# A change to a kernel

A Trainium2 kernel in raw Bass. Each change is traced through the code before it is run; then its result is given, and at the end why.

## The inputs

From the reference program:

~~~python
D_MODEL = 1024
BATCH = 1
SEQ = 512
DEPTH = 2
MEM_LEN = 256
EPS = 1e-6
ATTN_HEADS = 4
ATTN_HEAD_DIM = 64
ATTN_WIDTH = ATTN_HEADS * ATTN_HEAD_DIM
DILATED_PATTERNS = ((128, 1), (512, 4), (2048, 16))
WINDOW_BLOCK = 128
ROPE_THETA = 500000.0
ROPE_DIM = ATTN_HEAD_DIM // 4
CONV_GROUPS = 4
CONV_WIDTH = D_MODEL // 4
CONV_K = 3
GDN_HEADS = 4
GDN_HEAD_DIM = 128
GDN_WIDTH = GDN_HEADS * GDN_HEAD_DIM
GDN_CONV_K = 4
GDN_CHUNK = 64
MIX_WIDTH = ATTN_WIDTH + CONV_WIDTH + GDN_WIDTH
IN_SPLITS = (ATTN_WIDTH, ATTN_WIDTH, ATTN_WIDTH,
             CONV_WIDTH, CONV_WIDTH, CONV_WIDTH,
             GDN_WIDTH, GDN_WIDTH, GDN_WIDTH, GDN_HEADS, GDN_HEADS, GDN_WIDTH)
IN_WIDTH = 3 * ATTN_WIDTH + 3 * CONV_WIDTH + 4 * GDN_WIDTH + 2 * GDN_HEADS
XATTN_HEADS = 4
XATTN_HEAD_DIM = D_MODEL // XATTN_HEADS
XATTN_WIDTH = XATTN_HEADS * XATTN_HEAD_DIM
FFN_HIDDEN = -(-8 * D_MODEL // (3 * 256)) * 256
GRID_W = 64
CTX_LEN = 256
HEAD_DIM = 64
ROPE_THETA_2 = 10000.0
def setup_inputs(seed=0):
    out = dict(first_inputs(seed))
    for name, value in second_inputs(seed + 1).items():
        if name != "x":
            out[name + "_2"] = value
    return out
def setup_inputs(seed=0):
    import zlib
    import numpy as np
    out = dict(_drawn_inputs(seed))
    spreads = {}
    factors = {'gdn_norm': 3.819,
     'norm_xattn_pre': 2.991,
     'norm_xattn_post': 2.98,
     'norm_ffn_pre': 2.729,
     'norm_ffn_post': 3.915,
     'ctx_2': 8.0,
     'c_ctx_2': 3.63,
     'mod_b_2': 8.0,
     'norm_g_2': 8.0,
     'a_q_gain_2': 8.0,
     'a_k_gain_2': 8.0,
     'b_sink_2': 8.0,
     'c_dw_b_2': 60.599,
     'c_ln_g_2': 32.172,
     'c_ln_b_2': 64.0,
     'd_rpb_2': 169.419}
    for name, (base, spread) in spreads.items():
        noise = np.random.default_rng([zlib.crc32(name.encode()), seed]).standard_normal(out[name].shape)
        drawn = base * np.exp(spread * noise) if base else spread * noise
        out[name] = __import__('jax').numpy.asarray(drawn.astype(out[name].dtype))
    for name, factor in factors.items():
        out[name] = (out[name] * factor).astype(out[name].dtype)
    return out
~~~

## The kernel

This version passes the check below. Parts that the changes do not touch are left out, as marked.

~~~python
import itertools
from contextlib import ExitStack
import numpy as np
import concourse.bass as bass
from concourse import mybir
P = 128
D = 1024
KC = D // P
S = 512
TT = S // P
M = 256
MT = M // P
# ... lines 13 to 30 left out
QG = 2 * P
# ... lines 32 to 82 left out
def packed_weights(inputs):
    blocks = []
    for name, l, c0, n in weight_chunks():
# ... lines 86 to 88 left out
        blocks.append(w.reshape(-1, P, P))
    blocks = np.concatenate(blocks)
    tiles = blocks.reshape(-1, KC, P, P).transpose(0, 2, 1, 3)
# ... lines 92 to 248 left out
        assert key not in self.jobs, key
# ... lines 250 to 273 left out
            self.mark(("bank_filled", *key), "w_used", self.tiles)
        return self.sem("w_used"), 1
def build(nc, dram, out, book):
# ... lines 277 to 289 left out
    with ctx:
# ... lines 291 to 336 left out
        with ExitStack() as u1:
            g_qkv = sb(u1, "g_qkv", [P, 12, S])
            g_gate = sb(u1, "g_gate", [P, GH, S])
            with ExitStack() as u1a:
# ... lines 341 to 344 left out
                s_buf = sb(u1a, "s_buf", [P, 6, S])
                p_t = sb(u1a, "p_t", [P, TT, S])
# ... lines 347 to 380 left out
        with ExitStack() as u4:
            cT = sb(u4, "cT", [P, KC, M])
            with ExitStack() as u5:
# ... lines 384 to 388 left out
                with ExitStack() as u5a:
                    e_s = sb(u5a, "e_s", [P, 6, S + M])
                    e_pt = sb(u5a, "e_pt", [P, 2, 6, QG])
# ... lines 392 to 394 left out
        with ExitStack() as u7:
            d_s = sb(u7, "d_s", [P, 6, S + M])
            d_pt = sb(u7, "d_pt", [P, 2, 6, QG])
# ... lines 398 to 412 left out
        def C(name, a=0, b=None):
            at, w = cc[name]
            return con[:, at + a:at + (w if b is None else b)]
# ... lines 416 to 453 left out
        blocks = [0]
# ... lines 455 to 459 left out
        def product_steps(pe, key, inputs, kc=KC, width=P, need=None):
            outs = [claim(pe, name, *key, hold=True) for name, _, _, _ in inputs]
            for k in range(kc):
                t, b = divmod(blocks[0], KC)
# ... lines 464 to 482 left out
                blocks[0] += 1
                if k == kc - 1:
                    for name, _, _, _ in inputs:
                        book.release(name, *key)
                        book.tiles_by[(name, *key)] = blocks[0] // KC
                yield
        def group_pe(pe, jobs, need, last=True, hold=False):
            first = blocks[0] // KC
# ... lines 491 to 507 left out
            if last:
                blocks[0] += KC * len(jobs)
        def group_steps(pe, jobs, order, need, hold=False):
            first = blocks[0] // KC
            outs = [claim(pe, name, *key, hold=True) for key, (name, _, _, _) in jobs]
            waited = set()
            for k, j in order:
# ... lines 515 to 526 left out
                if k == KC - 1:
# ... lines 528 to 531 left out
                    blocks[0] += KC
                yield
        def group_tiles_pe(pe, keys, inputs, need):
            first = blocks[0] // KC
# ... lines 536 to 554 left out
            blocks[0] += KC * len(keys)
        def pre_norm_act(act, key, gain, src, hi, n, sources, before_rms=(), after=None):
# ... lines 557 to 565 left out
        def squares_act(act, key, src, n, wait=None, after=None):
# ... lines 567 to 574 left out
        def rms_act(act, key, n, scale=1.0 / D):
# ... lines 576 to 581 left out
        def sum_squares_dve(dve, key, n, after=None, count=KC):
# ... lines 583 to 605 left out
        def pre_norm_dve(dve, key, gain, src, hi, lo, n, after=None):
# ... lines 607 to 612 left out
        def post_norm_act(act, key, y, after=None, rms=True):
# ... lines 614 to 657 left out
        def split_act(act, src, c, key, n=S, hi=None):
            act.activation((a_hi if hi is None else hi)[:, c, :n], src, ACT.Copy).then_inc(*done("hi", *key, c))
        def split_dve(dve, src, c, key, n=S, hi=None, lo=None):
            dve.wait_ge(*when("hi", *key, c))
            dve.tensor_tensor((a_lo if lo is None else lo)[:, c, :n], src,
                              (a_hi if hi is None else hi)[:, c, :n].bitcast(f32), ALU.subtract)\
# ... lines 664 to 674 left out
        def att_turn_pe(pe, key, u, unit, s):
            pe.wait_ge(*when("p", *key, u))
            c = 0
            for i, (k0, nk, _, _) in enumerate(unit["parts"]):
                b = claim(pe, "pt", *key, u, i)
                for j in range(nk // P):
                    mm = pe.transpose(b[:, P * j:P * j + P], s[:, u % s.shape[1], c:c + P], ident)
                    c += P
                mm.then_inc(*filled("pt", *key, u, i))
        def att_values_pe(pe, key, units, us, terms):
            for u in us:
                for i in range(len(units[u]["parts"])):
                    pe.wait_ge(*when("pt_in", *key, u, i))
            lanes = {units[u]["lane"]: units[u]["head"] for u in us}
            spans = {}
            for u in us:
                for k0, nk, _, _ in units[u]["parts"]:
                    for kt in range(k0 // P, (k0 + nk) // P):
                        q0 = units[u]["q0"]
                        lo, hi = spans.get(kt, (q0, q0))
                        spans[kt] = (min(lo, q0), max(hi, q0 + P))
            order = sorted(spans, key=lambda kt: spans[kt][0] - spans[kt][1])
            base = units[us[0]]["q0"]
            for o in range(len(terms[0][1](0, lanes[0]))):
                b = claim(pe, "o", *key, us[-1], o)
                for n, (kt, (pt, vt)) in enumerate(itertools.product(order, terms)):
                    lo, hi = spans[kt]
                    for lane, head_no in lanes.items():
                        v = vt(kt, head_no)[o]
                        rows = v.shape[-1]
                        mm = pe.matmul(b[rows * lane:rows * lane + rows, lo - base:hi - base], v,
                                       pt(lane, kt, kt + 1, lo - base, hi - base)[:, 0, :],
                                       start=n == 0, stop=n == len(order) * len(terms) - 1, skip_group_check=True)
                mm.then_inc(*filled("o", *key, us[-1], o))
        def group_end(units, u):
            return u == len(units) - 1 or units[u + 1]["group"] != units[u]["group"]
        def group_of(units, u):
            return [v for v in range(u + 1) if units[v]["group"] == units[u]["group"]]
# ... lines 713 to 719 stand in the diff
            steps = [list(range(u, u + lanes)) for u in range(0, len(units), lanes)]
            ahead = s.shape[1] // lanes - 1
            pending = None
            for i in range(len(steps) + ahead + 1):
                if at and i in at:
                    at[i]()
                for event in (need_at or {}).get(i, ()):
                    pe.wait_ge(*when(*event))
                if i < len(steps):
                    att_scores_pe(pe, key, steps[i], units)
                if fill:
                    for _ in range(blocks(i)):
                        next(fill, None)
                if last and i >= len(steps) + ahead - 1:
                    last[i - (len(steps) + ahead - 1)]()
                turns = [i - ahead] if 0 <= i - ahead < len(steps) else []
                if turn_first and i >= len(steps):
                    if i == len(steps):
                        for step in range(i - ahead, i - ahead + turn_first):
                            for v in steps[step]:
# ... lines 740 to 751 stand in the diff
                for _ in fill:
                    pass
        def att_col(u, i):
            return col[:, 16 + 8 * (u % 2) + i:17 + 8 * (u % 2) + i]
        def attention_dve(dve, key, units, s, before=None, between=None):
            ns = s.shape[1]
            def maxima(u):
                parts = units[u]["parts"]
                if u >= ns:
                    dve.wait_ge(*when("bank_filled", "pt", *key, u - ns, len(units[u - ns]["parts"]) - 1))
                c = 0
                for i, (k0, nk, _, mask) in enumerate(parts):
                    b = bank(dve, "s", *key, u, i)
                    m = C("zero").broadcast_to([P, nk]) if mask is None else mask
                    if i:
                        dve.wait_ge(*when("s_in", *key, u, i - 1))
                    first = units[u]["sink"] if units[u].get("sink") is not None else -3.0e38
                    dve.tensor_tensor_reduce(s[:, u % ns, c:c + nk], b[:, :nk], m, 1.0,
                                             att_col(u, i - 1) if i else first, ALU.add, ALU.max,
                                             att_col(u, i))\
                       .then_inc(*freed("s", *key, u, i, also=("s_in", *key, u, i)))
                    c += nk
                dve.wait_ge(*when("s_in", *key, u, len(parts) - 1))
                if u >= 2:
                    dve.wait_ge(*when("p", *key, u - 2))
                dve.tensor_scalar(att_col(u, 2), att_col(u, len(parts) - 1), -1.0, None, ALU.mult)\
                   .then_inc(*done("max", *key, u))
            def divide(u):
                n = sum(nk for _, nk, _, _ in units[u]["parts"])
                dve.wait_ge(*when("exp", *key, u))
                if units[u].get("sink") is not None:
                    dve.tensor_tensor(att_col(u, 3), att_col(u, 3), att_col(u, 5), ALU.add)\
                       .then_inc(*done("sum_sink", *key, u))
                    dve.wait_ge(*when("sum_sink", *key, u))
                dve.reciprocal(att_col(u, 4), att_col(u, 3)).then_inc(*done("rsum", *key, u))
                dve.wait_ge(*when("rsum", *key, u))
                dve.tensor_scalar(s[:, u % ns, :n], s[:, u % ns, :n], att_col(u, 4), None, ALU.mult)\
                   .then_inc(*done("p", *key, u))
            for u in range(len(units) + 1):
                if u < len(units):
                    if before:
                        before(u)
                    maxima(u)
                if u:
# ... lines 796 to 805 stand in the diff
                    act.wait_ge(*when("max", *key, u))
                    if units[u].get("sink") is not None:
                        act.activation(att_col(u, 5), units[u]["sink"], ACT.Exp, bias=att_col(u, 2))\
                           .then_inc(*done("exp_sink", *key, u))
                    act.activation(s[:, u % ns, :n], s[:, u % ns, :n], ACT.Exp, bias=att_col(u, 2),
# ... lines 811 to 816 stand in the diff
                v = u - ahead
                if 0 <= v < len(units):
                    unit = units[v]
                    for i, (k0, nk, _, _) in enumerate(unit["parts"]):
                        b = bank(act, "pt", *key, v, i)
                        base = units[group_of(units, v)[0]]["q0"]
                        q0 = unit["q0"] - base
                        act.activation(pt(unit["lane"], k0 // P, (k0 + nk) // P, q0, q0 + P),
                                       b[:, :nk].rearrange("p (k q) -> p k q", q=P), ACT.Copy)\
                           .then_inc(*(done("pt_hi", *key, v, i) if split
# ... lines 827 to 832 stand in the diff
            return lambda lane, k0, k1, q0, q1: buffer[:, lane, k0:k1, q0:q1]
        JOBS = [job for job in in_jobs() if job[0][:2] != "gg"]
        GDN = [n for n, _, _ in JOBS if n[:2] in ("gk", "gq", "gv")]
        def g_index(name):
            return 3 * int(name[2]) + {"gq": 0, "gk": 1, "gv": 2}[name[:2]]
        def conv_index(name):
            return int(name[2]) + {"gq": 0, "gk": 4, "gv": 8}[name[:2]]
        def att_units(l):
            units = []
            for c in range(AH // 2):
                for t in range(TT):
                    for lane in range(2):
                        lo = AD * lane
                        q = a_qk[lo:lo + AD, 2 * c, P * t:P * t + P]
                        k = a_qk[lo:lo + AD, 2 * c + 1, 0:P * (t + 1)]
                        units.append({"head": 2 * c + lane, "lane": lane, "group": (c, t // 2), "q0": P * t,
                                      "parts": [(0, P * (t + 1), [(q, k)], cmask[:, P * (TT - 1 - t):S])]})
            return units
        att_pt = pair_tiles(p_t[:, :, :].rearrange("p a b -> p (a b)").rearrange("p (l k q) -> p l k q", l=2, q=QG))
        def in_product_pe(pe, l):
            together = 0
            if l:
                together = 3
                group_pe(pe, [((l,), (name, a_hi, a_lo, S)) for name, _, _ in JOBS[:together]],
                         inputs_ready(("mix", l)))
            for i, (name, _, width) in enumerate(JOBS):
                if i < together:
                    continue
                steps = product_steps(pe, (l,), [(name, a_hi, a_lo, S)], width=width,
                                      need=inputs_ready(("mix", l)) if i == 0 else None)
                if name == "ak0":
                    l2_sums = l2_sums_pe(pe, l)
                for k, _ in enumerate(steps):
                    if name in ("ak0", "av0"):
# ... lines 867 to 961 left out
        def gate_steps(pe, l):
            for h in range(GH):
                yield from product_steps(pe, (l,), [(f"gg{h}", a_hi, a_lo, S)])
        GATE_BLOCKS = [2, 3, 3, 4, 3, 3, 4, 4, 3, 3]
        def gate_unit(h):
            ended = [i for i in range(len(GATE_BLOCKS)) if sum(GATE_BLOCKS[:i + 1]) >= KC * (h + 1)][0]
# ... lines 968 to 982 left out
        def att_between_act(act, l):
            units = att_units(l)
            after = len(units) + s_buf.shape[1] - lanes_of(units)
            def between(u):
# ... lines 987 to 992 left out
            return between
# ... lines 994 to 1018 left out
        def att_between_dve(dve, l):
            short = short_conv_steps(dve, l, 1)
            def between(u):
# ... lines 1022 to 1024 left out
            return between
# ... lines 1026 to 1052 left out
        def rope_att_dve(dve, l, i):
# ... lines 1054 to 1056 left out
            dve.tensor_tensor(s_buf[:, i % 2, :], b[:, :], rope_t[:, 1, :], ALU.mult)\
# ... lines 1058 to 1062 left out
            dve.tensor_tensor(a_qk[:, i, :], a_qk[:, i, :], s_buf[:, i % 2, :], ALU.add)\
# ... lines 1064 to 1069 left out
        def att_take_act(l):
            def take(act, u):
                c, half = att_units(l)[u]["group"]
                b = bank(act, "o", "att", l, u, 0)
                act.activation(tmp[:, c, QG * half:QG * half + QG], b[:, :QG], ACT.Copy)\
                   .then_inc(*freed("o", "att", l, u, 0, also=("att_out", l, c, half)))
            return take
# ... lines 1077 to 1099 left out
        def rstd_pe(pe, key, n, hold=False):
# ... lines 1101 to 1178 left out
        MIX_GROUP = 3
        MIX_ORDER = [(k, j) for half in (range(KC // 2), range(KC // 2, KC)) for j in range(MIX_GROUP) for k in half]
        def gdn_pe(pe, l):
# ... lines 1182 to 1240 left out
            fill = group_steps(pe, [(("mix_post", l, c), ("y", a_hi, a_lo, S)) for c in range(MIX_GROUP)],
                               MIX_ORDER, inputs_ready(("out", l)), hold=True)
            for n in range(TT):
                tok = slice(P * n, P * n + P)
                st = state[:, (n - 1) % 2, :]
                if n:
# ... lines 1247 to 1252 left out
                    next(fill)
# ... lines 1254 to 1262 left out
                next(fill)
# ... lines 1264 to 1279 left out
            next(fill)
            out_sums_pe(pe, l, TT - 1)
            next(fill)
            out_row_pe(pe, l, TT - 1)
            for _ in fill:
# ... lines 1285 to 1444 left out
        def gdn_dve(dve, l):
# ... lines 1446 to 1453 left out
            def products(n):
# ... lines 1455 to 1464 left out
                op.then_inc(*done("blocks", l, n))
                dve.wait_ge(*when("blocks", l, n))
# ... lines 1467 to 1842 left out
        def even_units():
            units = []
            for x in range(2):
                for c in range(CC):
                    for t in range(TT + MT):
                        for lane in range(2):
                            h, lo = 2 * c + lane, AD * lane
                            qt = e_q[lo:lo + AD, CC * x + c, P * t:P * t + P]
                            k = e_kd[lo:lo + AD, 2 * x + h // 4, :]
                            parts = [(S, M, [(qt, k[:, CTX])], None)]
                            if t < TT:
                                a, z = (0, TT) if x == 0 else (max(0, t - 1), min(TT, t + 2))
                                mask = bmask[:, P * (a - t + 1):P * (z - t + 1)] if x else None
                                parts.insert(0, (P * a, P * (z - a), [(qt, k[:, P * a:P * z])], mask))
                            units.append({"head": QH * x + h, "lane": lane, "group": (CC * x + c, t // 2), "q0": P * t,
                                          "sink": G("sink", h) if x else None, "parts": parts})
            return units
        def even_values(kt, h):
            x, g = h // QH, (h % QH) // 4
            return [e_vt[:, kt, P * x + AD * g:P * x + AD * g + AD]]
        def even_take(units):
            def take(act, u):
                c, third = units[u]["group"]
                b = bank(act, "o", "even", u, 0)
                act.activation(e_q[:, c, QG * third:QG * third + QG], b[:, :QG], ACT.Copy)\
                   .then_inc(*freed("o", "even", u, 0, also=("e_out", c, third)))
            return take
# ... lines 1870 to 1885 left out
        def even_gate_take_act(act, u):
            c = even_gate_ended(u)
            if c is not None:
# ... lines 1889 to 1895 left out
        def even_gate_high_act(act, u):
            c = even_gate_ended(u)
            if c is not None and c < KC - 1:
# ... lines 1899 to 1904 left out
        def even_gate_split_dve(dve, u):
            c = even_gate_ended(u - 1)
            if c is not None:
# ... lines 1908 to 2018 left out
        def odd_gate_steps(pe):
            for name in ODD_GATE:
                yield from product_steps(pe, (1,), both(name)[:1])
# ... lines 2022 to 2193 left out
        def odd_units():
            units = []
            for c in range(CC):
                for t in range(TT):
                    for lane in range(2):
                        h, lo = 2 * c + lane, AD * lane
                        q = d_q[lo:lo + AD, c, P * t:P * t + P]
                        at = GW * (NROW - 1 - 2 * t)
                        units.append({"head": h, "lane": lane, "group": (c, t // 2), "q0": P * t,
                                      "parts": [(0, S, [(q, d_k[lo:lo + AD, c, LAT])], bias_of(h)[:, at:at + S]),
                                                (S, M, [(q, d_k[lo:lo + AD, c, CTX])], None)]})
            return units
# ... lines 2206 to 2218 left out
        def odd_take(act, u):
            c, half = u // (2 * TT), u // TT % 2
            b = bank(act, "o", "odd", u, 0)
            act.activation(d_q[:, c, QG * half:QG * half + QG], b[:, :QG], ACT.Copy)\
               .then_inc(*freed("o", "odd", u, 0, also=("d_out", c, half)))
            if half and c + 2 < CC:
                act.wait_ge(*when("s_in", "odd", u, 0))
# ... lines 2226 to 2239 left out
                    load_bias(act, h)
            if u == ODD_LAST:
                for c in range(2):
                    conformer_silu_act(act, c)
                    odd_silu_act(act, c)
            if u == ODD_LAST + 4:
                for c in range(1, CC):
                    odd_high_act(act, c)
                odd_silu_act(act, CC)
        def odd_out_act(act):
            for c in range(CC, KC):
                if c + 1 < KC:
                    odd_silu_act(act, c + 1)
                odd_high_act(act, c)
        def odd_out_dve(dve):
            def gated(c):
                dve.wait_ge(*(when("c_silu", c) if c < CC else when("d_out", c - CC, 1)))
                dve.wait_ge(*when("odd_gate", c))
                dve.tensor_tensor(odd_value(c), odd_value(c), odd_gate(c), ALU.mult).then_inc(*done("odd_gated", c))
            def low(c):
                split_dve(dve, odd_value(c), c, ("d_mix",), hi=b_hi, lo=b_lo)
            for c in range(2):
                gated(c)
            low(0)
            for c in range(2, CC):
                gated(c)
            for c in range(1, CC):
                low(c)
            lo_after(dve, f"{ODD_GATE[2 * CC - 1]}/lat", 1)
            for c in range(CC, KC):
                gated(c)
                if c > CC:
                    low(c - 1)
            low(KC - 1)
# ... lines 2274 to 2280 stand in the diff
            even_out_pe(pe)
            warm_pe(pe, 2, "m2", 1)
            ssq_pe(pe, ("m2", 1, "lat"), S)
            ctx_ssq_pe(pe, 1)
            warm_pe(pe, 1, "m2_rstd", 1)
            rstd_pe(pe, ("m2", 1, "lat"), S)
            ctx_rstd_pe(pe, 1)
            warm_pe(pe, 1, "odd_in")
            odd_in_pe(pe)
# ... lines 2290 to 2296 stand in the diff
                             VAR_STEPS[1] + 1: lambda: book.release("c_var")})
            group_tiles_pe(pe, [(1, 0), (1, 1)], [("d_y", b_hi, b_lo, S)], inputs_ready(("d_mix",)))
            for c in range(2, KC):
                product(pe, (1, c), [("d_y", b_hi, b_lo, S)])
            warm_pe(pe, 1, "final_sq")
            last_ssq_pe(pe, ("final",))
            warm_pe(pe, 1, "final")
            rstd_pe(pe, ("final",), S)
        def second_act(act):
            act.wait_ge(*when("bank_filled", "y", "f_post", DEPTH - 1, KC - 1))
            act.dma_start(cT[:, :, :], dram["ctxT"]).then_inc(*loaded("c_in2"))
            act.dma_start(rope_t[:, :, :], dram["axial"]).then_inc(*loaded("axial"))
# ... lines 2309 to 2315 stand in the diff
            load_sqrt_act(act)
            odd_squares_act(act)
            rms_act(act, ("m2", 1, "lat"), S)
            ctx_rms_act(act, 1)
            hi_after(act, "e_y/lat", 0, KC - 1)
            mod_high_act(act, 1, PARTS[0])
            mod_high_act(act, 1, PARTS[1], 0, 2)
            for name, *_ in OJ[:2]:
# ... lines 2324 to 2330 stand in the diff
            odd_out_act(act)
            load_sqrt_act(act)
            for c in range(KC):
                hi_after(act, "d_y", 1, min(c, KC - 1 - SPLIT))
                act.wait_ge(*when("h3", c))
                if c >= 2:
                    act.wait_ge(*when("sq_added", "final", c - 2))
                act.activation(sq[:, c % 2, :], hT[:, c, :], ACT.Square).then_inc(*done("sq", "final", c))
            rms_act(act, ("final",), S)
            for c in range(KC):
                act.wait_ge(*when("out_ready", c))
                act.dma_start(out[:, c, :], hT[:, c, :]).then_inc(*loaded("out", c))
            act.wait_ge(*when("out", KC - 1))
        def second_dve(dve):
            even_begin_dve(dve, tmp)
            even_prep_dve(dve)
            dve.wait_ge(*when("bmask"))
            attention_dve(dve, ("even",), even_units(), e_s, between=lambda u: even_gate_split_dve(dve, u))
            even_gate_dve(dve)
            mod_gain_dve(dve, 1)
            even_out_dve(dve)
            inverse_dve(dve, ("m2", 1, "lat"), S)
            ctx_inverse_dve(dve, 1)
            lo_after(dve, "e_y/lat", 0, KC - 1)
            mod_chunks_dve(dve, 1, PARTS[0])
            mod_chunks_dve(dve, 1, PARTS[1], 0, 2)
            for name, *_ in OJ[:2]:
                lo_after(dve, f"{name}/lat", 1)
            mod_chunks_dve(dve, 1, PARTS[1], 2)
            taps = conformer_dve(dve)
            attention_dve(dve, ("odd",), odd_units(), d_s,
                          before=lambda u: bias_dve(dve, u),
                          between=lambda u: (odd_gate_split_dve(dve, u), conformer_between_dve(dve, u, taps)))
            odd_out_dve(dve)
# ... lines 2365 to 2524 left out
        def x_prob_dve(dve, l, u):
            b = bank(dve, "pt", "x", l, u, 0)
            dve.wait_ge(*when("pt_hi", "x", l, u, 0))
            tok = slice(P * (u % TT), P * (u % TT) + P)
            dve.tensor_tensor(xpt_lo[:, :, tok], b[:, :M].rearrange("p (k q) -> p k q", q=P),
                              xpt_hi[:, :, tok].bitcast(f32), ALU.subtract)\
               .then_inc(*freed("pt", "x", l, u, 0, also=("pt_in", "x", l, u, 0)))
# ... lines 2532 to 2563 left out
        def x_take_act(l):
            def take(act, u):
                h = u // TT
                for o in range(2):
                    c = 2 * h + o
                    b = bank(act, "o", "x", l, u, o)
                    if c == KC // 2:
                        act.wait_ge(*when("xq_raw", l, KC - 1))
                    act.activation(xo_hi[c], b[:, :], ACT.Copy).then_inc(*done("hi", "xo", l, c))
            return take
# ... lines 2574 to 2581 left out
        def ffn_pe(pe, l):
            group_pe(pe, [((l, j), (name, a_hi, a_lo, S)) for name, j in FFN_FIRST], inputs_ready(("f", l)))
            for j in range(1, FC):
                if j > 1:
                    steps = product_steps(pe, (l, j), [("gate_p", a_hi, a_lo, S)])
                    for k, _ in enumerate(steps):
# ... lines 2588 to 2622 left out
        def ffn_act(act, l):
# ... lines 2624 to 2627 left out
            def split(j):
                act.wait_ge(*when("hidden", l, j))
                split_act(act, tmp[:, 4 * (j % 2) + 3, :], j, ("hid", l), hi=f_hi)
            for j in range(FC):
# ... lines 2632 to 2634 left out
                split(j)
# ... lines 2636 to 2707 left out
        def rope_table_dve(dve):
            two_pi = 2 * np.pi
            part1 = 6.28125
            part2 = two_pi - part1
            magic = 1.5 * 2.0 ** 23
            ang, n, r = acc[:, 0, :], acc[:, 1, :], pad[:, 0, 0:S]
            def step(op, i):
                op.then_inc(*done("rope_step", i))
                dve.wait_ge(*when("rope_step", i))
            dve.wait_ge(*when("pos"))
            step(dve.tensor_copy(r, pos[:, :]), "f")
            step(dve.tensor_scalar(ang, r, C("inv_freq"), None, ALU.mult), "ang")
            for w, quarter in ((0, 0.25), (1, 0.0)):
                step(dve.tensor_scalar(n, ang, 1 / two_pi, quarter, ALU.mult, ALU.add), (w, 0))
                step(dve.tensor_scalar(n, n, magic, None, ALU.add), (w, 1))
                step(dve.tensor_scalar(n, n, magic, None, ALU.subtract), (w, 2))
                step(dve.scalar_tensor_tensor(out=r, in0=n, scalar=-part1, in1=ang, op0=ALU.mult, op1=ALU.add), (w, 3))
                step(dve.scalar_tensor_tensor(out=r, in0=n, scalar=-part2, in1=r, op0=ALU.mult, op1=ALU.add), (w, 4))
                step(dve.tensor_scalar(r, r, two_pi * quarter, 3.1415925, ALU.add, ALU.min), (w, 5))
                dve.tensor_scalar(rope_t[:, w, :], r, -3.1415925, None, ALU.max).then_inc(*done("angle", w))
                dve.wait_ge(*when("angle", w))
        def rope_table_act(act):
            for w in range(2):
                act.wait_ge(*when("angle", w))
                act.activation(rope_t[:, w, :], rope_t[:, w, :], ACT.Sin).then_inc(*done("rope_table", w))
            act.wait_ge(*when("rope_table", 1))
        def h_before(l):
            return (lambda c: (f"h_in{c}",)) if l == 0 else (lambda c: ("h", "f_post", l - 1, c))
        block = ctx.enter_context(nc.Block())
        layers = range(DEPTH)
        @block.tensor
        def _(pe):
            for l in layers:
                in_product_pe(pe, l)
# ... lines 2742 to 2748 stand in the diff
                    product(pe, ("mix_post", l, c), [("y", a_hi, a_lo, S)])
                    if c == 4:
                        ssq_pe(pe, ("mem", l), M)
                    if c == 5:
                        rstd_pe(pe, ("mem", l), M)
                        book.go_on_at("ssq", "mem", l)
                    if c == 6:
                        for first in reversed(range(MIX_GROUP)):
                            book.release("y", "mix_post", l, first)
                        book.go_on_at("y", "mix_post", l, 0)
                memory_product_pe(pe, l)
                x_product_pe(pe, l)
                attention_pe(pe, ("x", l), x_units(l), x_s,
                             [(x_tiles(xpt_hi), x_values(xvt_hi)), (x_tiles(xpt_lo), x_values(xvt_hi)),
                              (x_tiles(xpt_hi), x_values(xvt_lo))],
                             need=[("xk_in", l, 1), ("xvt_in", l, 3), ("xq_in", l, 1)],
                             need_at={TT: [("xq_in", l, 3)], 2 * TT: [("xq_in", l, 5)], 3 * TT: [("xq_in", l, 7)]},
                             fill=x_steps(pe, l), blocks=x_blocks)
                for c in range(X_POST, KC):
                    product(pe, ("x_post", l, c), [("y", xo_hi, xo_lo, S)])
                last_ssq_pe(pe, ("x_post", l))
                warm_pe(pe, 1, "x_rstd", l)
                rstd_pe(pe, ("x_post", l), S)
                warm_pe(pe, 2, "f", l)
                ffn_pe(pe, l)
                last_ssq_pe(pe, ("f_post", l))
                warm_pe(pe, 1, "f_rstd", l)
                rstd_pe(pe, ("f_post", l), S)
                warm_pe(pe, 2, "mix", l + 1)
            second_pe(pe)
        @block.sync
        def _(sp):
            sp.dma_start(par[:, :], dram["params"]).then_inc(*loaded("params"))
            load_weights(sp)
        @block.scalar
        def _(act):
            for c in range(KC):
                act.dma_start(hT[:, c, :], dram["xT"][:, c, :]).then_inc(*loaded(f"h_in{c}"))
            act.dma_start(pos[:, :], dram["positions"].broadcast_to([P, S])).then_inc(*loaded("pos"))
            act.wait_ge(*when("col_zero"))
            act.activation(col[:, 14:15], col[:, 14:15], ACT.Copy)
            act.wait_ge(*when("params"))
            for l in layers:
                for c in range(KC):
                    high_act(act, ("mix", l), f"mix_pre{l}", hT, a_hi, S, h_before(l), c)
                    if l == 0 and c == 0:
                        split_hi(act, 1)
                split_hi(act, SPLIT)
                if l == 0:
                    act.wait_ge(*when("consts"))
                squares_act(act, ("mix", l), lambda c: hT[:, c, :], S,
                            after=(lambda c: group_after_act(act, [(name, l) for name, _, _ in JOBS[:3]], c)) if l else None)
                for name, _, _ in JOBS[:2]:
                    hi_after(act, name, l)
                rms_act(act, ("mix", l), S)
                hi_after(act, JOBS[3 if l else 2][0], l)
                rstd_act(act, ("mix", l), S)
# ... lines 2806 to 2812 stand in the diff
                memory_norm_act(act, l)
                memory_product_act(act, l)
                attention_act(act, ("x", l), x_units(l), x_s, x_tiles(xpt_hi), x_take_act(l),
                              between=lambda u: x_between_act(act, l, u),
                              behind=lambda u: x_behind_act(act, l, u), split=True)
                hi_after(act, "y", "x_post", l, 0)
                post_norm_act(act, ("x_post", l), y_x, after=lambda c: hi_after(act, "y", "x_post", l, c))
                pre_norm_act(act, ("f", l), f"f_pre{l}", hT, a_hi, S, lambda c: ("h", "x_post", l, c),
                             after=lambda c: group_after_act(act, [(name, l, j) for name, j in FFN_FIRST], c))
                hi_after(act, "up_p", l, 1)
                rstd_act(act, ("f", l), S)
                ffn_act(act, l)
                down_act(act, l)
            second_act(act)
        @block.vector
        def _(dve):
            dve.memset(col[:, 14:15], 0.0).then_inc(*done("col_zero"))
            dve.wait_ge(*when("params"))
            for c in range(KC):
                low_dve(dve, ("mix", 0), "mix_pre0", hT, a_hi, a_lo, S, c)
                if c == 0:
                    split_lo(dve, 1)
            split_lo(dve, SPLIT)
            dve.wait_ge(*when("consts"))
            sum_squares_dve(dve, ("mix", 0), S)
            for l in layers:
                for name, _, _ in JOBS[:2]:
                    lo_after(dve, name, l)
                if l == 0:
                    rope_table_dve(dve)
                inverse_dve(dve, ("mix", l), S)
                lo_after(dve, JOBS[3 if l else 2][0], l)
                in_product_dve(dve, l)
                dve.wait_ge(*when("cmask", l))
                attention_dve(dve, ("att", l), att_units(l), s_buf, between=att_between_dve(dve, l))
                for u in range(len(att_units(l)) + 1, 2 * len(GATE_BLOCKS) + 1):
# ... lines 2849 to 2854 left out
                attention_dve(dve, ("x", l), x_units(l), x_s,
                              before=lambda u: u >= X_PROB_LAG and x_prob_dve(dve, l, u - X_PROB_LAG),
                              between=lambda u: x_between_dve(dve, l, u))
# ... lines 2858 to 2914 left out
~~~

## The check

Each version is built for the chip and then run in the instruction-level simulator with its race detector on. The run must end, and the outputs must be finite and agree with the reference within bounds. A version can fail by a data race, a semaphore race, a deadlock, NaN or inf, wrong values, a read of memory that it has not written, or a refusal by the build. The simulator fills memory that was never written with NaN and refuses most reads of bytes that still belong to an earlier tile.

## Change 1, to the kernel above

~~~diff
--- before.py
+++ after.py
@@ -713,7 +713,7 @@
         def lanes_of(units):
             return 1 + max(unit["lane"] for unit in units)
         def attention_pe(pe, key, units, s, terms, need=(), fill=None, blocks=None, need_at=None, last=None, at=None,
-                         turn_first=0):
+                         turn_first=0, late=False):
             for event in need:
                 pe.wait_ge(*when(*event))
             lanes = lanes_of(units)
@@ -740,12 +740,15 @@
                                 att_turn_pe(pe, key, v, units[v], s)
                     if i - len(steps) < turn_first:
                         turns = []
-                if pending is not None:
+                if pending is not None and not (late and turns):
                     att_values_pe(pe, key, units, group_of(units, pending), terms)
                     pending = None
                 for step in turns:
                     for v in steps[step]:
                         att_turn_pe(pe, key, v, units[v], s)
+                if pending is not None:
+                    att_values_pe(pe, key, units, group_of(units, pending), terms)
+                    pending = None
                 if 0 <= i - ahead < len(steps) and group_end(units, steps[i - ahead][-1]):
                     pending = steps[i - ahead][-1]
             if fill:
@@ -796,10 +799,10 @@
                     divide(u - 1)
                 if between:
                     between(u)
-        def attention_act(act, key, units, s, pt, take, between=None, behind=None, split=False):
+        def attention_act(act, key, units, s, pt, take, between=None, behind=None, split=False, late=False):
             ns = s.shape[1]
             ahead = ns - lanes_of(units)
-            pending = None
+            pending = later = None
             for u in range(len(units) + ahead + 1):
                 if u < len(units):
                     n = sum(nk for _, nk, _, _ in units[u]["parts"])
@@ -811,6 +814,8 @@
                                    accum_out=att_col(u, 3)).then_inc(*done("exp", *key, u))
                 if between:
                     between(u)
+                if pending is not None and late and u < len(units) + ahead:
+                    later, pending = pending, None
                 if pending is not None:
                     take(act, pending)
                     pending = None
@@ -827,6 +832,9 @@
                                        else freed("pt", *key, v, i, also=("pt_in", *key, v, i))))
                     if group_end(units, v):
                         pending = v
+                if later is not None and v >= later + lanes_of(units):
+                    take(act, later)
+                    later = None
                 if behind:
                     behind(u)
         def pair_tiles(buffer):
@@ -2274,7 +2282,7 @@
         def second_pe(pe):
             ctx_rstd_pe(pe, 0)
             even_in_pe(pe)
-            attention_pe(pe, ("even",), even_units(), e_s, [(pair_tiles(e_pt), even_values)], turn_first=2,
+            attention_pe(pe, ("even",), even_units(), e_s, [(pair_tiles(e_pt), even_values)], turn_first=2, late=True,
                          need=[("e_roped", f"aq{CC - 1}"), ("e_kd", 0, 1, 1), ("e_vt_in", "bv", 1)],
                          need_at={CC * (TT + MT): [("e_roped", SWAPS[-1]), ("e_kd", 1, 1, 1)]},
                          fill=even_gate_steps(pe), blocks=even_gate_blocks)
@@ -2290,7 +2298,7 @@
             attention_pe(pe, ("odd",), odd_units(), d_s,
                          [(pair_tiles(d_pt), lambda kt, h: [d_vt[:, kt, AD * h:AD * h + AD]])],
                          need=[("d_vt_in", 5), ("dq", CC - 1), ("dk", CC - 1, "ctx")],
-                         fill=odd_gate_steps(pe), blocks=lambda i: 4, turn_first=1,
+                         fill=odd_gate_steps(pe), blocks=lambda i: 4, turn_first=1, late=True,
                          at={MEAN_STEP: lambda: conformer_mean_pe(pe),
                              VAR_STEPS[0]: lambda: conformer_var_pe(pe, 0),
                              VAR_STEPS[1]: lambda: conformer_var_pe(pe, 2),
@@ -2309,7 +2317,7 @@
             act.dma_start(bmask[:, :], dram["band_mask"]).then_inc(*loaded("bmask"))
             even_begin_act(act)
             even_in_act(act)
-            attention_act(act, ("even",), even_units(), e_s, pair_tiles(e_pt), even_take(even_units()),
+            attention_act(act, ("even",), even_units(), e_s, pair_tiles(e_pt), even_take(even_units()), late=True,
                           between=lambda u: (even_gate_take_act(act, u), even_tail_act(act, u)),
                           behind=lambda u: even_gate_high_act(act, u))
             even_gate_act(act)
@@ -2324,7 +2332,7 @@
                 hi_after(act, f"{name}/lat", 1)
             mod_high_act(act, 1, PARTS[1], 2)
             odd_in_act(act)
-            attention_act(act, ("odd",), odd_units(), d_s, pair_tiles(d_pt), odd_take,
+            attention_act(act, ("odd",), odd_units(), d_s, pair_tiles(d_pt), odd_take, late=True,
                           between=lambda u: (odd_gate_take_act(act, u), conformer_between_act(act, u),
                                              odd_tail_act(act, u)),
                           behind=lambda u: odd_gate_high_act(act, u))
@@ -2742,7 +2750,7 @@
                 attention_pe(pe, ("att", l), att_units(l), s_buf,
                              [(att_pt, lambda kt, h: [a_vt[:, kt, AD * h:AD * h + AD]])],
                              need=[("roped", l, i) for i in range(4)] + [("avt_in", l, 1)],
-                             fill=gate_steps(pe, l), blocks=lambda i: (GATE_BLOCKS + [0])[min(i, len(GATE_BLOCKS))],
+                             late=True, fill=gate_steps(pe, l), blocks=lambda i: (GATE_BLOCKS + [0])[min(i, len(GATE_BLOCKS))],
                              last=(lambda: gdn_rows_pe(pe, l, 0), lambda: (gdn_rows_pe(pe, l, 1), gdn_grams_pe(pe, l, 0))))
                 gdn_pe(pe, l)
                 for c in range(MIX_GROUP, KC):
@@ -2806,7 +2814,7 @@
                 if l == 0:
                     rope_table_act(act)
                 in_product_act(act, l)
-                attention_act(act, ("att", l), att_units(l), s_buf, att_pt, att_take_act(l),
+                attention_act(act, ("att", l), att_units(l), s_buf, att_pt, att_take_act(l), late=True,
                               between=att_between_act(act, l))
                 gdn_act(act, l)
                 memory_act(act, l)
~~~

### Trace

1. Diff by hunk.
- `attention_pe` signature: gains `late=False`.
- `attention_pe` body: with `late` and non-empty `turns`, `att_values_pe` for the pending group moves after `att_turn_pe` of the next step. This touches the "pt" and "o" banks and the order of PE reads of the `pt` buffers.
- `attention_act` signature and state: gains `late` and `later`.
- `attention_act`, before the take: `pending` moves to `later` unless it is the last iteration.
- `attention_act`, after the pt copies: `take(act, later)` once `v >= later + lanes_of(units)`.
- Call sites: `late=True` for "even", "odd" and ("att", l), on both PE and ACT. The "x" attention stays as it was. No allocation changes: `p_t`, `e_pt` and `d_pt` keep their shapes.

2. First, the geometry for ("att", 0). `s_buf` is [P, 6, S], so ns = 6 and lanes = 2. AH = 4 is consistent with ATTN_HEADS, TT = 4, and the loops give 2*4*2 = 16 units in 8 steps. On PE `ahead = 6 // 2 - 1 = 2`; on ACT `ahead = 6 - 2 = 4`. Group (0, 0) is units 0..3 (t = 0, 1), and group (0, 1) is units 4..7 (t = 2, 3).

3. PE, first trips.
- i = 0, 1: scores for steps 0 and 1, then the fill; no turns yet.
- i = 2: turns = [0], so units 0 and 1 are transposed.
- i = 3: turns = [1], units 2 and 3; the group ends, so pending = 3.
- i = 4: scores for units 8 and 9, then the fill. turns = [2], so `not (late and turns)` is false and the values are skipped. Units 4 and 5 are transposed, each ending in `mm.then_inc(*filled("pt", *key, u, i))`. The new block then runs `att_values_pe` for units 0..3, which waits only on `pt_in` of units 0..3.

Before the change, the values of units 0..3 stood ahead of the transposes of units 4 and 5.

4. ACT, the same stretch.
- u = 7: v = 3 is copied, pending = 3.
- u = 8: the exp of unit 8, `between`, then `later, pending = 3, None`. v = 4: `b = bank(act, "pt", *key, 4, 0)`, then the copy into `pt(...)`. The test `4 >= 3 + 2` fails, so no take.
- u = 9: v = 5 is copied; `5 >= 5` holds, so `take(act, 3)` runs.

Both copies of step 2 now precede the take, and the take is where ACT obtains the "o" bank of group (0, 0).

5. Do those copies land on bytes that the values of group (0, 0) still read? `att_pt` views `p_t`, 4*512 = 2048 elements per partition, as l=2, k=4, q=256. All 2048 are used, and no group index exists.
- Unit 4 has q0 = 256, and `base = units[group_of(units, v)[0]]["q0"]` is unit 4's own q0, 256. So `q0 = 0`, and the copy writes lane 0, kt 0..2, q 0..127. Unit 5 writes the same range of lane 1.
- Values of units 0..3: base = 0. Spans: kt 0 is seen by t = 0 and 1, so (0, 256); kt 1 is seen by t = 1 only, so (128, 256). For kt 0 the moving operand is `pt(lane, 0, 1, 0, 256)`.

The overlap is lane 0 and 1, kt 0, q 0..127. It is the same storage with different contents: unit 4's probabilities over unit 0's.

6. Does anything order ACT's write after PE's read? ACT's copy of unit 4 needs the fill of its pt bank, which comes from the transposes that now sit ahead of the value matmuls in PE's queue. The exp of unit 8 waits on "max", which depends on DVE and on scores issued at i = 4, before the values. DVE's `maxima(8)` waits on `bank_filled pt` of unit 2, and `divide` waits on exp. None of these waits counts an increment from the values of group (0, 0). The former guard was `take(act, pending)`: its `b = bank(act, "o", "att", l, u, 0)` stood before the copy of unit 4. It now stands behind the copy of unit 5. ACT and PE are separate engines that synchronize only by semaphores, as the Trainium skill's architecture page says, so the write is unordered with the read.

7. Could `between` supply a wait? `att_between_act` is left out in its body. The gate fill at i = 4 is issued before the transposes. A wait on gate blocks of step i = 4 or earlier would not cover the values. A later gate fill, at i = 5, would follow the values, but nothing printed makes u = 8 wait for that. The same question can be asked of "even" and "odd", whose `between` functions are also unseen; three independent hidden guards would be required.

8. Could `claim(pe, "o", ...)` order the two the other way? It would wait for an earlier holder of the bank. The allocation of banks is left out. Were that holder the pt bank of unit 4, the matmul would read overwritten bytes and the values would be wrong. With separate pt and o banks the accesses are simply unordered.

9. Deadlock? PE turns units 4 and 5, whose banks ACT frees without the take. PE then runs the values, ACT takes at u = 9, and the next o claim comes at i = 6. On the printed lines no cycle appears. At the end of ("att", 0), i = 10: turns = [], so the first block runs the values; ACT at u = 20 fails `u < 20` and takes at once. The drain is sound.

10. "even": `e_pt` [P, 2, 6, QG] is again one buffer per lane. Unit 4 (t = 2, x = 0) copies kt 0..3 and the two context tiles 4..5 at q 0..127, while the values of units 0..3 read kt 0..5 at q 0..255. Same fault. At i = len(steps) with `turn_first=2`, the last two steps are turned and the values follow, with ACT's take again late. "odd": `d_pt` has the same shape, and every unit covers all six tiles. Same fault.

11. Weighing. The new order lets ACT overwrite the probability tiles of a group that PE has yet to multiply, at every boundary between two groups of the three late attentions. It is met first in layer 0, at ACT u = 8 against the PE values of step i = 4. ACT's copy starts once unit 4's transposes finish, with no wait that orders it against the matmuls that read the tile, so the race detector should report unordered accesses to `p_t`. Wrong values are the second possibility, should a hidden claim order the write first. The forecast is a data race.

Verdict before the run: it fails with a data race (chance of passing: 4 in 100).

### Result

The version failed with a data race.

~~~text
RaceCondition: Single-core race (core 0)
READ(p_t) without proper synchronization with prior op WRITE(p_t) which is Activation instruction #106, but this READ is only synchronized with Activation instructions through #104.
Prior Instruction I-16055 : ACT Activation wait:S[bank_filled]>=26 out=[dt.float32@p_t_set:[[2048, 128], [256, 3], [1, 128]]] in=[dt.float32@bank4_set:[[512, 128], [1, 384]], 0, 1, 0] func=ActivationFunctionType.Copy  update:S[bank_free4]++1
Current Instruction I-901 :  PE Matmult wait:S[bank_free6]>=6 out=[dt.float32@bank6_set:[[512, 64], [1, 256]]] in=[dt.float32@p_t_set:[[2048, 128], [1, 256]], dt.float32@a_vt_set:[[1024, 128], [1, 64]]] start_tensor_calc=True stop_tensor_calc=False tile_size=(128, 64) tile_position=(0, 0) 
~~~

## Trying a fix

Steps 5 and 6 found it. The reported write is ACT #106, three tiles of `p_t` copied from `bank4`; the PE matmul reading 256 columns into `bank6` is synchronized only through #104. A wait for the group's filled "o" bank must precede the next group's first copy, in all three late attentions.

~~~diff
--- before.py
+++ after.py
@@ -816,4 +816,5 @@
                     between(u)
                 if pending is not None and late and u < len(units) + ahead:
+                    act.wait_ge(*when("bank_filled", "o", *key, pending, 0))
                     later, pending = pending, None
                 if pending is not None:
~~~

The filled "o" bank is signalled by the last value matmul, so the wait orders every read of the old probabilities before the next copy; transposes still precede values and the take stays behind the copies. PE's values need only earlier copies, unless their "o" claim lands on a bank that ACT frees after the wait. A left-out `between` that awaits the postponed output could also deadlock. Both look less likely than a pass. Chance of passing: 72 in 100.

The patched version passed the check.

The pass confirms that ACT's wait on the group's filled "o" bank suffices, and that neither the claims nor the left-out `between` bodies, at which the forecast guessed, deadlock; the patched version was not run on a chip. This cures the fault. PE's new order and the later take stay. Given up is the overlap of the next group's copies with the values. The line is shared, so "even" and "odd" need no other edit.

## Why change 1 failed

The deciding rule comes from the code: a copy into the shared probability tiles has to follow the value matmuls of the group before that read the bytes it overwrites. Until the change, `take(act, pending)` stood ahead of that copy, and its `bank(act, "o", ...)` was one guard. In "att" the copy's own wait for its filled pt bank was a second, because PE issued the values ahead of the transposes that fill that bank. The change took both away. The Trainium skill's architecture page calls unsynced concurrent access to the same memory a real hazard, so a chip could multiply overwritten probabilities (not run).

The trace in hindsight. The forecast was right. Steps 5 and 6 decided it: same bytes at q 0..127, and no increment from the values before ACT's copy. One word is false: step 3 says that `att_values_pe` waits "only" on `pt_in`, but it also claims the "o" bank, and the message prints that wait as `S[bank_free6]>=6`. Step 8 takes the claim up, and the verdict does not change. Step 6 is also wrong to name the take as the only former guard: by the old order that step 3 gives, the wait for unit 4's filled pt bank covered the values as well.

The first run settles step 7 for "att": the hidden `between` supplies no guard. It settles step 8 for the reported pair: the copy reads bank4 and the matmul writes bank6, so no claim of the pt bank orders them. Steps 7 and 8 rested on left-out lines and said so; step 6 leaned on the unseen body of `bank`.

The same fault named in step 10 for "even" and "odd" was not reached by that run. The patched version has it in neither, since the added wait stands in the shared `attention_act`, before the next group's copies.

To carry over. When a change moves a consumer's reads behind the producer step that permits the next overwrite of a single-buffered tile, find the waits that held the overwriting engine back and check that at least one still precedes the overwrite and still covers those reads. A wait can stay in its place and cease to cover them when the other engine's order changes.
